# A change to a kernel

A Trainium2 kernel in raw Bass. Each change is traced through the code before it is run; then its result is given, and at the end why.

## The inputs

From the reference program:

~~~python
D_MODEL = 1024
BATCH = 1
SEQ = 256
DEPTH = 2
N_ATTN = (DEPTH + 1) // 2
N_LRU = DEPTH // 2
N_DENSE = (DEPTH + 1) // 2
N_MOE = DEPTH // 2
N_HEADS = 8
HEAD_DIM = D_MODEL // N_HEADS // 2
V_DIM = 2 * HEAD_DIM
Q_BLOCK = 128
SCALE = HEAD_DIM ** -0.5
NEG_INF = -1e30
NUM_BUCKETS = 32
MAX_EXACT = NUM_BUCKETS // 2
MAX_DISTANCE = 128
D_RNN = 1280
N_LRU_BLOCKS = 10
LRU_BLOCK = D_RNN // N_LRU_BLOCKS
CONV_WIDTH = 4
LRU_C = 8.0
D_FF = 2816
N_EXPERTS = 8
TOP_K = 2
D_FF_EXPERT = 3584
NORM_EPS = 1e-6
SUBLN_EPS = 1e-5
kernel_name = "hybrid_diffattn_rglru_moe"
~~~

The reference program's inputs, by name, type and shape:

~~~text
x: float32 [1, 256, 1024]
norm_mix: float32 [2, 1024]
norm_ffn: float32 [2, 1024]
norm_final: float32 [1024]
rel_bias: float32 [32, 8]
attn_w_qkv: float32 [1, 1024, 3072]
attn_w_o: float32 [1, 1024, 1024]
attn_lambda_q1: float32 [1, 64]
attn_lambda_k1: float32 [1, 64]
attn_lambda_q2: float32 [1, 64]
attn_lambda_k2: float32 [1, 64]
attn_subln: float32 [1, 128]
lru_w_in: float32 [1, 1024, 2560]
lru_conv_w: float32 [1, 4, 1280]
lru_conv_b: float32 [1, 1280]
lru_gate_a_w: float32 [1, 10, 128, 128]
lru_gate_a_b: float32 [1, 1280]
lru_gate_x_w: float32 [1, 10, 128, 128]
lru_gate_x_b: float32 [1, 1280]
lru_lambda: float32 [1, 1280]
lru_w_out: float32 [1, 1280, 1024]
ffn_w_gate: float32 [1, 1024, 2816]
ffn_w_up: float32 [1, 1024, 2816]
ffn_w_down: float32 [1, 2816, 1024]
moe_router: float32 [1, 1024, 8]
moe_w_gate: float32 [1, 8, 1024, 3584]
moe_w_up: float32 [1, 8, 1024, 3584]
moe_w_down: float32 [1, 8, 3584, 1024]
~~~

## The kernel

This version passes the check below. Parts that the changes do not touch are left out, as marked.

~~~python
import math
from contextlib import ExitStack
import numpy as np
import concourse.bass as bass
from concourse import mybir
F32 = mybir.dt.float32
F32R = mybir.dt.float32r
BF16 = mybir.dt.bfloat16
I32 = mybir.dt.int32
ALU = mybir.AluOpType
ACT = mybir.ActivationFunctionType
AX_X = mybir.AxisListType.X
P = 128
# ... lines 14 to 19 left out
def build_trunk(nc, x, norm_mix, norm_ffn, norm_final, rel_bias, w_qkv, w_o, lq1, lk1, lq2, lk2, subln,
                w_in, conv_w, conv_b, ga_w, ga_b, gx_w, gx_b, lam_p, w_out,
                f_gate, f_up, f_down, router, m_gate, m_up, m_down, out):
    _, S, D = x.shape
    NB = S // P
    KC = D // P
    HEADS = rel_bias.shape[1]
# ... lines 27 to 30 left out
    LAM_INIT = 0.8 - 0.6 * math.exp(0.0)
# ... lines 32 to 34 left out
    E = m_gate.shape[1]
# ... lines 36 to 46 left out
    PIECE = 2048
# ... lines 48 to 53 left out
    static = []
    wq = w_qkv[0]
    for pair in range(HEADS // 2):
        static += [cols8(wq, 256 * pair), cols8(wq, D + 256 * pair)]
    P_V = len(static)
    for part in range(2):
# ... lines 60 to 93 left out
    XR, WR, HR = 3, 4, 4
# ... lines 95 to 97 left out
    def land_slot(n):
        return XR + n % WR if n < P_MOE else (n - P_MOE) % (XR + WR)
# ... lines 100 to 104 left out
    def half_slot(n):
        return n % HR if n < P_MOE else HALF[(n - P_MOE) % PASS]
# ... lines 107 to 128 left out
    with ExitStack() as ctx:
        def sb(name, shape, dt=F32):
            return ctx.enter_context(nc.sbuf_tensor(name, shape, dt))
        def sem(name):
            return ctx.enter_context(nc.semaphore(name))
        w_ring = sb("w_ring", [P, WR, PIECE])
        w_hi = sb("w_hi", [P, HR, PIECE], F32R)
        w_lo = sb("w_lo", [P, HR, PIECE], F32R)
        xres = sb("xres", [P, NB, D])
        hn = sb("hn", [P, NB, D])
# ... lines 139 to 143 left out
        ident = sb("ident", [P, P])
# ... lines 145 to 150 left out
        ss = small[:, 2:4]
        rstd = small[:, 4:6]
        nt = small[:, 6:8]
        lam_e = small[:, 10:12]
        ntmp = small[:, 12:14]
        sd = small[:, 8:10]
# ... lines 157 to 164 left out
        warm = small[:, 370:375]
# ... lines 166 to 181 left out
        gcol = small[:, 392:392 + 4 * KC]
        ss4 = small[:, 426:430].rearrange("p (b h) -> p b h", b=NB)
        sub_col = small[:, 392 + 4 * KC:393 + 4 * KC]
# ... lines 185 to 192 left out
        qT = work[:, 0:2048].rearrange("p (h t) -> p h t", h=HEADS)
        kT = work[:, 2048:4096].rearrange("p (h t) -> p h t", h=HEADS)
# ... lines 195 to 202 left out
        g_rows = work[0:4 * KC + 1, 10624:10752]
# ... lines 204 to 219 left out
        root_row = hn[:, 1, 0:S]
# ... lines 221 to 234 left out
        pair = work[:, 2240:2368].rearrange("p (b e f) -> p b e f", b=NB, e=E)
# ... lines 236 to 241 left out
        def land(n):
            s = land_slot(n)
            return x_ring[:, s, :] if s < XR else w_ring[:, s - XR, :]
# ... lines 245 to 247 left out
        ps = ctx.enter_context(nc.psum_tensor("ps", [P, 8, 512], F32))
# ... lines 249 to 257 left out
        landed = [sem(f"landed{s}") for s in range(XR + WR)]
        hi_ready, lo_ready, piece_used = sem("hi_ready"), sem("lo_ready"), sem("piece_used")
        in_x, in_table = [sem(f"in_x{b}") for b in range(NB)], sem("in_table")
        in_small, in_gain, in_lru, in_rel, rel_out = (sem("in_small"), sem("in_gain"),
                                                            sem("in_lru"), sem("in_rel"), sem("rel_out"))
        consts, late_consts = sem("consts"), sem("late_consts")
        dve_link, act_link, pool_link = sem("dve_link"), sem("act_link"), sem("pool_link")
        x_ready, sq_ready, var_ready, root_ready, hn_ready = (sem("x_ready"), sem("sq_ready"), sem("var_ready"),
                                                              sem("root_ready"), sem("hn_ready"))
        xt_ps, xt_hi_ok, xt_lo_ok = sem("xt_ps"), sem("xt_hi_ok"), sem("xt_lo_ok")
        prm_ps, prm_ok, rel_row_ok = sem("prm_ps"), sem("prm_ok"), sem("rel_row_ok")
        in_rows, sub_ok, osq_ok = sem("in_rows"), sem("sub_ok"), sem("osq_ok")
        lam_dot, lam_exp, decay_exp, decay_in = sem("lam_dot"), sem("lam_exp"), sem("decay_exp"), sem("decay_in")
        q_out, k_out, v_out_a, v_out_d = sem("q_out"), sem("k_out"), sem("v_out_a"), sem("v_out_d")
# ... lines 272 to 287 left out
        ys_hi, ys_lo, sc_ps, sc_ok, out_done = sem("ys_hi"), sem("ys_lo"), sem("sc_ps"), sem("sc_ok"), sem("out_done")
        member_ok, slot_ps, slot_ok, ys_ok = sem("member_ok"), sem("slot_ps"), sem("slot_ok"), sem("ys_ok")
        slot_link, col_ok, y_done = sem("slot_link"), sem("col_ok"), sem("y_done")
        last_ok = sem("last_ok")
# ... lines 292 to 318 stand in the diff
                if n == P_IN - 3:
                    sp.wait_ge(on_ready, 4)
                    sp.dma_start(gain[:, :], norm_ffn[1:2, :].to_broadcast([P, D])).then_inc(in_gain, 16)
                    sp.dma_start(wga, ga_w[0].rearrange("n d e -> d n e")).then_inc(in_lru, 16)
                    sp.dma_start(wgx, gx_w[0].rearrange("n d e -> d n e")).then_inc(in_lru, 16)
                load(n, static[n])
            sp.wait_ge(y_ok, 4)
# ... lines 326 to 332 stand in the diff
            with nc.sync.If(total > E):
                with nc.sync.Fori(E, total) as p:
                    e = nc.sync.value_load(small[0:1, bass.ds(p + (312 - E), 1)].bitcast(I32), min_val=0,
                                           max_val=E - 1)
                    for j, src in enumerate(expert_pieces(e)):
                        load(P_MOE + j, src, uses=p)
            sp.wait_ge(rows_in_x, total * 16 + (INIT - 16))
# ... lines 340 to 346 stand in the diff
        def _(pool):
            nc.gpsimd.memset(ident[:, :], 0.0).then_inc(pool_link, 1)
            nc.gpsimd.memset(tri[:, :], 0.0).then_inc(pool_link, 1)
            pool.wait_ge(pool_link, 2)
            nc.gpsimd.affine_select(out=ident[:, :], in_=ident[:, :], compare_op=ALU.not_equal, fill=1.0,
                                    base=0, pattern=[[-1, P]], channel_multiplier=1).then_inc(consts, 1)
            with nc.allow_non_contiguous_dma(reason="small parameters"):
# ... lines 354 to 356 left out
                for k, (src, n) in enumerate(rows):
# ... lines 358 to 361 left out
                nc.gpsimd.tensor_scalar(relT, relT, 1.0 / SCALE, None, ALU.mult).then_inc(rel_scaled, 1)
                pool.wait_ge(rel_scaled, 1)
                buckets = [bucket_of(n, BUCKETS, BUCKETS // 2, 128) for n in range(S)]
                single = BUCKETS // 2
                nc.gpsimd.tensor_copy(rel_row[:, P - 1:P - 1 + single], relT[:, 0:single])
                for k in range(single, BUCKETS):
                    n0, n1 = P - 1 + buckets.index(k), P - 1 + S - buckets[::-1].index(k)
                    ins = nc.gpsimd.tensor_copy(rel_row[:, n0:n1], relT[:, k:k + 1].to_broadcast([HEADS, n1 - n0]))
# ... lines 370 to 372 left out
                for k, a in enumerate((lq1, lk1, lq2, lk2)):
                    pool.dma_start(lamv[:, k, :], a[0:1, :].to_broadcast([P, HD])).then_inc(in_small, 16)
                pool.dma_start(rw[:, :, :], router[0].rearrange("(c p) e -> p c e", p=P)).then_inc(in_small, 16)
            pool.wait_ge(rel_out, 16)
            skew = bass.AP(rel_scratch.tensor, 0, [[1, P], [3 * P, HEADS], [1, S]])
# ... lines 378 to 388 left out
            nc.gpsimd.iota(spare_row, pattern=[[1, 1]], base=1 + S, channel_multiplier=1,
# ... lines 390 to 397 left out
            pool.wait_ge(in_gain, 16)
            for k, (b, o) in enumerate(H_PARTS):
                pool.wait_ge(x_ready, 10 + k)
# ... lines 401 to 407 stand in the diff
                pool.wait_ge(slot_ok, p + 2)
                nc.gpsimd.sem_inc(pool_go, 1)
                nc.gpsimd.indirect_dma_start(out=fetched, out_offset=None, in_=h_rows[:, :],
                                             in_offset=bass.IndirectOffsetOnAxis(ap=fetch_rows, axis=0),
                                             ).then_inc(rows_in_h, 16)
            def add_back(p):
# ... lines 414 to 417 left out
                nc.gpsimd.indirect_dma_start(out=x_rows[:, :],
                                             out_offset=bass.IndirectOffsetOnAxis(ap=add_rows, axis=0),
                                             in_=y_rows, in_offset=None, compute_op=ALU.add).then_inc(rows_in_x, 16)
# ... lines 421 to 430 left out
            for half in range(2):
                o = slice(512 * half, 512 * half + 512)
                pool.wait_ge(sc_ok, 1 + 2 * half)
                nc.gpsimd.tensor_tensor(hn[:, 0, o], xres[:, 0, o], gain[:, o], ALU.mult).then_inc(xg_ok, 1)
        @block.scalar
        def _(act):
            links = [0]
            done = [0]
            def copy(out, in_):
                return nc.scalar.activation(out, in_, ACT.Copy)
            def hi_upto(n):
                while done[0] <= n:
                    k = done[0]
                    act.wait_ge(landed[land_slot(k)], 16 * landings(k))
                    if k >= half_back(k):
                        act.wait_ge(piece_used, k - half_back(k) + 1)
# ... lines 447 to 457 stand in the diff
                if t:
                    act.wait_ge(x_ready, 4 * (t - 1) + (2 + 2 * b if t == 3 else 3 + b))
                else:
                    act.wait_ge(in_x[b], 16)
                if (t, b) == (3, 1):
                    act.wait_ge(sq_ready, 2 * t + 1)
                nc.scalar.activation(row_squares if t == 3 else hn[:, b, :], xres[:, b, :], ACT.Square,
                                     accum_out=ss[:, b:b + 1]).then_inc(sq_ready, 1)
            def xt_gain(g, chunks, banks, count):
                for c in chunks:
                    act.wait_ge(xt_ps, count + c + 1)
                    o = 256 * (c // len(banks))
                    nc.scalar.activation(xt_hi[:, c, :], ps[:, banks[c % len(banks)], o:o + 256], ACT.Copy,
                                         scale=gcol[:, g + c:g + c + 1]).then_inc(xt_hi_ok, 1)
            def root(t):
                act.wait_ge(var_ready, t + 1)
                nc.scalar.activation(sd, nt, ACT.Sqrt).then_inc(root_ready, 1)
            def xt_sub(count, banks, c0):
                for j, b in enumerate(banks):
                    act.wait_ge(xt_ps, count + j + 1)
                    nc.scalar.activation(xt_hi[:, c0 + 2 * j:c0 + 2 * j + 2, :].rearrange("p c t -> p (c t)"), ps[:, b, :],
                                         ACT.Copy, scale=sub_col).then_inc(xt_hi_ok, 1)
            def exps(h):
                act.wait_ge(masked, 4 * (h + 1))
                for c in range(2):
                    for b in range(2):
                        seg = ex[:, h % 2, c, 256 * (1 - b):256 + 128 * (1 - b)]
                        k = 2 * c + b
                        nc.scalar.activation(seg, seg, ACT.Exp, bias=mx[:, h % 2, k:k + 1], scale=-1.0,
                                             accum_out=es[:, h % 2, k:k + 1]).then_inc(exp_done, 1)
            def aT_out(h):
                act.wait_ge(t_done, h + 1)
                copy(aT[h], ps[:, 2, 0:384]).then_inc(aT_ok, 1)
            def o_square(j):
# ... lines 492 to 504 stand in the diff
                                     ACT.Sqrt).then_inc(oroot, 1)
            def second_hi(m):
                if m == 0:
# ... lines 508 to 542 stand in the diff
            aT_out(1)
            hi_upto(9)
# ... lines 545 to 551 stand in the diff
            aT_out(3)
            hi_upto(11)
            exps(5)
            aT_out(4)
            hi_upto(12)
            exps(6)
            v_evac(P_V + 1, 0, 6)
            aT_out(5)
            exps(7)
            o_square(0)
            o_square(1)
# ... lines 563 to 568 stand in the diff
            hi_upto(14)
            o_square(2)
            o_square(3)
            head_root(1)
# ... lines 573 to 579 stand in the diff
            hi_upto(P_FFN + 2)
            root(1)
            def aT_split_hi(k, subs):
                act.wait_ge(ft, k + 1)
                b = k % 2
                copy(aT_hi[:, 0:subs, P * b:P * b + P],
                     ps[:, 2 + b, 0:P * subs].rearrange("p (s t) -> p s t", s=subs)).then_inc(fh, 1)
            for i in range(FC + 1):
# ... lines 588 to 593 left out
                act.wait_ge(piece_used, f_gate_at(i) + (1 if last else 2))
                if i == 0:
                    act.wait_ge(rstd_ok, 2)
                for b in range(NB):
                    cols = 256 if last else CW
                    nc.scalar.activation(act_f[:, b, 0:cols], ps[:, b, 0:cols], ACT.Silu,
                                         scale=rstd[:, b:b + 1]).then_inc(fs, 1)
# ... lines 601 to 611 left out
            def recurrence_gates(j):
# ... lines 613 to 625 left out
                for m in range(2):
                    b = 2 * j + m
                    nc.scalar.activation(rt[:, b, :], ra[:, b, :], ACT.Tanh,
                                         scale=decay[:, b:b + 1]).then_inc(t_ok, 1)
# ... lines 630 to 636 left out
            for g in range(2):
                n0, n1 = g * RB // 2, (g + 1) * RB // 2
                nc.scalar.activation(hs[:, n0:n1, :], rt[:, n0:n1, :], ACT.Sqrt, scale=-1.0).then_inc(sqt_ok, 1)
            hi_upto(P_IN + RB - 1)
            for b in range(RB):
                nc.scalar.activation(ra[:, b, :], ra[:, b, :], ACT.Exp, scale=decay2[:, b:b + 1]).then_inc(a_ok, 1)
            act.wait_ge(sqt_ok, 2)
            def gelu(j):
                pair = gate[:, 2 * j:2 * j + 2, :]
                act.wait_ge(gate_raw, j + 1)
                nc.scalar.activation(pair, pair, ACT.Gelu_apprx_tanh).then_inc(gelu_ok, 1)
            def y_high(j):
                act.wait_ge(y_ok, j + 1)
                copy(yT_hi[:, 2 * j:2 * j + 2, :], gate[:, 2 * j:2 * j + 2, :]).then_inc(yh_ok, 1)
# ... lines 651 to 667 left out
            copy(xtf[:, 0:4, 0:P], ps[:, 0, :].rearrange("p (c t) -> p c t", c=4)).then_inc(xtf_a, 1)
            square_sum(3, 0)
            act.wait_ge(xt_ps, 30)
            copy(xtf[:, 0:4, P:S], ps[:, 6, :].rearrange("p (c t) -> p c t", c=4)).then_inc(xtf_a, 1)
# ... lines 672 to 687 left out
            def expert(p, final=False):
# ... lines 689 to 713 left out
                if not isinstance(p, int):
# ... lines 715 to 717 left out
                    nc.scalar.activation(y_rows, ps[:, D0:D0 + 2, :].rearrange("p a n -> p (a n)"), ACT.Copy,
                                         scale=slot_cur[:, 1:2]).then_inc(ys_ok, 1)
# ... lines 720 to 755 left out
            def y_high_rows(half):
                act.wait_ge(y_done, half + 1)
                nc.scalar.activation(y_hi[:, 512 * half:512 * half + 512], ps[:, D0 + half, :], ACT.Copy,
                                     scale=slot_cur[:, 1:2]).then_inc(ys_hi, 1)
            def out_squares(half, b):
                o = slice(512 * half, 512 * half + 512)
                act.wait_ge(sc_ok, NB * half + b + 1)
                nc.scalar.activation(squares[:, b, o], xres[:, b, o], ACT.Square, scale=D ** -0.5,
                                     accum_out=ss4[:, b, half:half + 1]).then_inc(sq_ready, 1)
# ... lines 765 to 771 left out
            act.wait_ge(rstd_ok, 5)
            for half in range(2):
                o = slice(512 * half, 512 * half + 512)
                act.wait_ge(xg_ok, 4 + half)
                nc.scalar.activation(hn[:, 0, o], hn[:, 0, o], ACT.Copy, scale=rstd[:, 0:1]).then_inc(out_ok, 1)
            for half in range(2):
                o = slice(512 * half, 512 * half + 512)
                act.wait_ge(out_ok, half + 1)
                act.dma_start(out[0, 0:P, o], hn[:, 0, o]).then_inc(out_done, 16)
        @block.vector
        def _(dve):
# ... lines 783 to 785 left out
            def link(ins):
                links[0] += 1
                ins.then_inc(dve_link, 1)
                dve.wait_ge(dve_link, links[0])
            def lo_upto(n):
                while done[0] <= n:
                    k = done[0]
                    dve.wait_ge(hi_ready, k + 1)
                    V.tensor_tensor(w_lo[:, half_slot(k), :], land(k), w_hi[:, half_slot(k), :].bitcast(F32),
                                    ALU.subtract).then_inc(lo_ready, 1)
                    done[0] += 1
            def rsqrt(out, var, root_of, tmp, last=None):
                link(V.reciprocal(out, root_of))
                link(V.scalar_tensor_tensor(tmp, out, -0.5, out, ALU.mult, ALU.mult))
                link(V.tensor_tensor(tmp, tmp, var, ALU.mult))
                if last is None:
                    link(V.scalar_tensor_tensor(out, tmp, 1.5, out, ALU.add, ALU.mult))
                else:
                    V.scalar_tensor_tensor(out, tmp, 1.5, out, ALU.add, ALU.mult).then_inc(rstd_ok, 1)
                    dve.wait_ge(rstd_ok, last)
            def variance(t):
                dve.wait_ge(sq_ready, 2 * t + 2)
                V.tensor_scalar(nt, ss, 1.0 / D, 1e-6, ALU.mult, ALU.add).then_inc(var_ready, 1)
            def inverse_root(t):
                dve.wait_ge(var_ready, t + 1)
                dve.wait_ge(root_ready, t + 1)
                rsqrt(rstd, nt, sd, ntmp, t + 1)
            def norm(t, gains):
# ... lines 814 to 816 left out
                for b in range(NB):
                    V.scalar_tensor_tensor(hn[:, b, :], xres[:, b, :], rstd[:, b:b + 1], gain[:, :],
                                           ALU.mult, ALU.mult).then_inc(hn_ready, 1)
            def xt_gain(g, chunks, banks, count):
                for c in chunks:
                    dve.wait_ge(xt_hi_ok, count + c + 1)
                    o = 256 * (c // len(banks))
                    V.scalar_tensor_tensor(xt_lo[:, c, :], ps[:, banks[c % len(banks)], o:o + 256],
                                           gcol[:, g + c:g + c + 1], xt_hi[:, c, :].bitcast(F32),
                                           ALU.mult, ALU.subtract).then_inc(xt_lo_ok, 1)
            def xt_sub(count, banks, c0):
                for j, b in enumerate(banks):
                    dve.wait_ge(xt_hi_ok, count + j + 1)
                    chunks = slice(c0 + 2 * j, c0 + 2 * j + 2)
                    V.scalar_tensor_tensor(xt_lo[:, chunks, :].rearrange("p c t -> p (c t)"), ps[:, b, :], sub_col,
                                           xt_hi[:, chunks, :].rearrange("p c t -> p (c t)").bitcast(F32),
                                           ALU.mult, ALU.subtract).then_inc(xt_lo_ok, 1)
            def mask(h):
# ... lines 835 to 839 left out
                for c in range(2):
                    for b in range(2):
                        n0, n1 = 256 * (1 - b), 256 + 128 * (1 - b)
                        k = 2 * c + b
                        V.tensor_tensor_reduce(out=ex[:, h % 2, c, n0:n1], in0=ps[:, 4 + c, n0:n1],
                                               in1=bias[:, h, P * (b + 1) - 1::-1], scale=-SCALE, scalar=3e38, op0=ALU.add,
                                               op1=ALU.min, accum_out=mx[:, h % 2, k:k + 1]).then_inc(masked, 1)
            def mix(h):
                dve.wait_ge(exp_done, 4 * (h + 1))
                r, e, s, m = er[:, h], ex[:, h % 2], es[:, h % 2], ratio[:, h % 2]
                link(V.reciprocal(r, s))
                link(V.scalar_tensor_tensor(m, s[:, 0:2], neg_lam, r[:, 2:4], ALU.mult, ALU.mult))
# ... lines 852 to 863 stand in the diff
                    return oss[:, i, 8 * k:8 * k + 8]
                def by_head(a):
                    return a.rearrange("p (h b) -> p h b", b=NB)
                link(V.tensor_tensor(by_head(st(3)), inv, inv, ALU.mult))
                for j in range(2):
                    dve.wait_ge(osq_ok, 2 * k + j + 1)
                    link(V.tensor_reduce(st(2)[:, 4 * j:4 * j + 4], o_sq[:, 4 * j:4 * j + 4, :], axis=AX_X, op=ALU.add))
                link(V.scalar_tensor_tensor(st(0), st(2), 1.0 / VD, st(3), ALU.mult, ALU.mult))
                V.tensor_scalar(st(0), st(0), 1e-5, None, ALU.add).then_inc(ovar, 1)
                dve.wait_ge(oroot, k + 1)
                rsqrt(st(2), st(0), st(1), st(3))
                link(V.tensor_tensor(by_head(st(2)), by_head(st(2)), inv, ALU.mult))
                for j in range(2):
                    V.tensor_tensor(o_pair[:, 2 * k + j, :].rearrange("p (n e) -> p n e", n=4),
                                    ps[:, O_BANKS[2 * k + j], :].rearrange("p (n e) -> p n e", n=4),
                                    st(2)[:, 4 * j:4 * j + 4].unsqueeze(2).to_broadcast([P, 4, VD]),
                                    ALU.mult).then_inc(on_ready, 1)
            def add_to_x(bank, b, half):
                xs = xres[:, b, 512 * half:512 * half + 512]
                V.tensor_tensor(xs, xs, ps[:, bank, :], ALU.add).then_inc(x_ready, 1)
            def second_lo(m):
                dve.wait_ge(hi_ready if m else w1_hi, 1 + m)
                V.tensor_tensor(head_cols(w_lo[:, half_slot(1), :], m), head_cols(land(1), m),
# ... lines 887 to 918 stand in the diff
            for k in range(2):
                V.tensor_tensor_reduce(out=lamj, in0=lamv[:, 2 * k, :], in1=lamv[:, 2 * k + 1, :], scale=1.0, scalar=0.0,
                                       op0=ALU.mult, op1=ALU.add, accum_out=lam_e[:, k:k + 1]).then_inc(lam_dot, 1)
                dve.wait_ge(lam_dot, k + 1)
            k_evac(3, 1)
            mask(1)
            dve.wait_ge(lam_exp, 1)
# ... lines 926 to 931 stand in the diff
            dve.wait_ge(prm_ps, 1)
            V.tensor_copy(prm, ps[:, 7, 0:8 * RB]).then_inc(prm_ok, 1)
            dve.wait_ge(prm_ok, 1)
            link(V.tensor_scalar(lt[:, 0, :], lamp, -1.0, None, ALU.mult))
            V.tensor_tensor(lt[:, 0, :], lt[:, 0, :], lamp, ALU.max).then_inc(dl_ok, 1)
            k_evac(5, 2)
# ... lines 938 to 947 stand in the diff
            mask(5)
            mix(4)
            lo_upto(10)
# ... lines 951 to 953 left out
            v_evac(P_V + 1, 0, 7)
# ... lines 955 to 959 left out
            dve.wait_ge(sub_ok, 1)
            xt_sub(8, (4, 5), 0)
            v_evac(P_V + 3, 1, 1)
# ... lines 963 to 967 left out
            dve.wait_ge(piece_used, P_WO + 3)
# ... lines 969 to 973 left out
            dve.wait_ge(piece_used, P_FFN)
# ... lines 975 to 979 left out
            def aT_split_lo(k, subs):
                dve.wait_ge(fh, k + 1)
                b = k % 2
                V.tensor_tensor(aT_lo[:, 0:subs, P * b:P * b + P],
                                ps[:, 2 + b, 0:P * subs].rearrange("p (s t) -> p s t", s=subs),
                                aT_hi[:, 0:subs, P * b:P * b + P].bitcast(F32), ALU.subtract).then_inc(fl, 1)
# ... lines 986 to 999 left out
            for i in range(FC + 1):
# ... lines 1001 to 1009 left out
                dve.wait_ge(piece_used, up_end)
                for b in range(NB):
                    cols = 256 if last else CW
                    dve.wait_ge(fs, 2 * i + b + 1)
                    V.scalar_tensor_tensor(act_f[:, b, 0:cols], ps[:, 2 + b, 0:cols], rstd[:, b:b + 1],
# ... lines 1015 to 1023 left out
            xt_gain(G_MIX1, range(4), L_BANKS, 20)
            dve.wait_ge(piece_used, P_IN)
            add_to_x(7, 1, 1)
            xt_gain(G_MIX1, range(4, 8), L_BANKS, 20)
            variance(2)
            inverse_root(2)
            V.memset(xb[:, :, 0:3], 0.0).then_inc(xb_zero, 1)
# ... lines 1031 to 1040 stand in the diff
            for j in range(RB // 2):
                dve.wait_ge(piece_used, P_IN + j + 1)
                if j:
                    dve.wait_ge(xc_ok, j)
                    times_root(xb[:, :, 3:3 + S], bank_pair(j % 2)).then_inc(xb_ok, 1)
                else:
                    link(V.tensor_tensor(xb[:, 0, 3:3 + S], ps[:, 0, 0:S], root_row, ALU.mult))
                    V.tensor_tensor(xb[:, 1, 3:3 + S], ps[:, 7, 0:S], root_row, ALU.mult).then_inc(xb_ok, 1)
# ... lines 1049 to 1052 left out
                for m in range(2):
                    b = 2 * j + m
                    V.tensor_scalar(xc[:, j % 2, m, :], xb[:, m, 3:3 + S], cvw[:, 3, b:b + 1], cvb[:, b:b + 1],
                                    ALU.mult, ALU.add).then_inc(dve_link, 1)
                links[0] += 2
                dve.wait_ge(dve_link, links[0])
                for tap in range(3):
                    for m in range(2):
                        b = 2 * j + m
                        ins = V.scalar_tensor_tensor(xc[:, j % 2, m, :], xb[:, m, tap:tap + S], cvw[:, tap, b:b + 1],
                                                     xc[:, j % 2, m, :], ALU.mult, ALU.add)
# ... lines 1064 to 1076 left out
            def scans(n0, n1):
                for n in range(n0, n1):
                    V.tensor_tensor_scan(hs[:, n, :], ra[:, n, :], ix[:, n, :], 0.0, ALU.mult,
                                         ALU.add).then_inc(dve_link, 1)
                    links[0] += 1
                dve.wait_ge(dve_link, links[0])
            def y_product(j):
                pair = gate[:, 2 * j:2 * j + 2, :]
                dve.wait_ge(gelu_ok, j + 1)
                V.tensor_tensor(pair, pair, hs[:, 2 * j:2 * j + 2, :], ALU.mult).then_inc(y_ok, 1)
            def y_low(j):
                dve.wait_ge(yh_ok, j + 1)
                V.tensor_tensor(yT_lo[:, 2 * j:2 * j + 2, :], gate[:, 2 * j:2 * j + 2, :],
                                yT_hi[:, 2 * j:2 * j + 2, :].bitcast(F32), ALU.subtract).then_inc(yl_ok, 1)
# ... lines 1091 to 1214 left out
            def expert(p, final=False):
# ... lines 1216 to 1243 left out
                def slots_in(bank, count):
# ... lines 1245 to 1247 left out
                    V.scalar_tensor_tensor(slot_next[:, 0:1], ps[:, bank, 0:1], -1.0, spare, ALU.add,
                                           ALU.add).then_inc(slot_link, 1)
# ... lines 1250 to 1266 left out
                if not final:
                    V.tensor_copy(member[:, :, 1:2], combs[:, :, bass.ds(p + 1, 1)]).then_inc(member_ok, 1)
                    V.tensor_copy(g_cur.unsqueeze(2), slots[:, :, bass.ds(p + 1, 1)]).then_inc(col_ok, 1)
# ... lines 1270 to 1278 left out
                if final:
                    dve.wait_ge(oht_ps, 1)
                    V.tensor_copy(onehotT, ps[:, TB, 0:S]).then_inc(oht_ok, 1)
# ... lines 1282 to 1305 left out
                if not final:
                    for j, b in enumerate((GB + 1, UB + 1)):
                        dve.wait_ge(gat_hi, p * 2 + (2 + j + 1))
                        V.tensor_tensor(xt_lo[:, 4 * j:4 * j + 4, 0:P], ps[:, b, :].rearrange("p (c t) -> p c t", c=4),
                                        xt_hi[:, 4 * j:4 * j + 4, 0:P].bitcast(F32), ALU.subtract).then_inc(gat_lo, 1)
# ... lines 1311 to 1319 left out
            for half in range(2):
                o = slice(512 * half, 512 * half + 512)
                dve.wait_ge(ys_hi, half + 1)
                V.scalar_tensor_tensor(y_lo[:, o], ps[:, D0 + half, :], slot_cur[:, 1:2], y_hi[:, o].bitcast(F32),
                                       ALU.mult, ALU.subtract).then_inc(ys_lo, 1)
                if half == 0:
                    dve.wait_ge(x_back, 16)
                for b in range(NB):
                    dve.wait_ge(sc_ps, NB * half + b + 1)
                    V.tensor_tensor(xres[:, b, o], xres[:, b, o], ps[:, NB * half + b, :], ALU.add).then_inc(sc_ok, 1)
            dve.wait_ge(sq_ready, 2 * 4 + 4)
            V.scalar_tensor_tensor(nt.unsqueeze(2), ss4[:, :, 0:1], 1e-6, ss4[:, :, 1:2], ALU.add,
# ... lines 1332 to 1338 stand in the diff
                                       ALU.mult, ALU.mult).then_inc(hn_ready, 1)
        @block.tensor
        def _(pe):
            T = nc.tensor
            def mm3(acc, xh, xl, wh, wl, start, stop, weights_stay=False):
                terms = ((xh, wh), (xl, wh), (xh, wl))
                for k, (a, b) in enumerate(terms):
                    stationary, moving = (b, a) if weights_stay else (a, b)
                    ins = T.matmul(acc, stationary, moving, start=start and k == 0, stop=stop and k == 2)
                return ins
            def piece(n):
                pe.wait_ge(lo_ready, n + 1)
                return w_hi[:, half_slot(n), :], w_lo[:, half_slot(n), :]
            def project8(n, bank, xt_from=None, each=2):
                wh, wl = (w.rearrange("p (c n) -> p c n", c=KC) for w in piece(n))
                for m in range(2):
                    for c in range(KC):
                        if xt_from is not None and m == 0 and c % each == 0:
                            pe.wait_ge(xt_lo_ok, xt_from + c // each + 1)
                        ins = mm3(ps[:, bank, 256 * m:256 * m + 256], xt_hi[:, c, :], xt_lo[:, c, :],
                                  wh[:, c, P * m:P * m + P], wl[:, c, P * m:P * m + P], c == 0, c == KC - 1, True)
                ins.then_inc(piece_used, 1)
            def project4(n, banks, half, cs=range(4), xt_from=None):
# ... lines 1362 to 1369 left out
                if 3 in cs:
                    ins.then_inc(piece_used, 1)
            def down(n, banks, ah, al, subs, first, last, bank_free=None):
# ... lines 1373 to 1381 left out
                ins.then_inc(piece_used, 1)
            def down_bank(n, bank, k, ah, al, subs, last):
# ... lines 1384 to 1388 left out
                ins.then_inc(piece_used if last else sum_ps, 1)
# ... lines 1390 to 1407 left out
            def keep_warm(bank, n):
                for _ in range(n):
                    T.matmul(ps[:, bank, :], xt_hi[:, 0, 0:P], xt_hi[:, 0:2, :], start=True, stop=True)
            def scores(h):
                if h:
                    pe.wait_ge(masked, 4 * h)
                pe.wait_ge(q_out, h // 2 + 1)
                pe.wait_ge(k_out, h // 2 + 1)
                for c in range(2):
                    rows = slice(HD * c, HD * c + HD)
                    T.matmul(ps[:, 4 + c, 0:256], qT[rows, h, P:S], kT[rows, h, 0:S], start=True, stop=True)
                    ins = T.matmul(ps[:, 4 + c, 256:384], qT[rows, h, 0:P], kT[rows, h, 0:P], start=True, stop=True)
                ins.then_inc(s_done, 1)
            def turn(h):
# ... lines 1422 to 1424 left out
                for k in range(3):
                    ins = T.transpose(ps[:, 2, P * k:P * k + P], ex[:, h % 2, 0, P * k:P * k + P], ident[:, :])
                ins.then_inc(t_done, 1)
            def values(h):
                pe.wait_ge(aT_ok, h + 1)
                e, a = slice(VD * h, VD * h + VD), aT[h]
                bank, o = O_BANKS[h // 2], 256 * (h % 2)
                T.matmul(ps[:, bank, o:o + P], a[:, 256:384], v[:, 0, e], start=True, stop=True)
# ... lines 1433 to 1479 stand in the diff
            turn(0)
            scores(2)
            pe.wait_ge(k_out, 2)
            project8(5, 1)
            turn(1)
            scores(3)
            pe.wait_ge(q_out, 3)
            project8(6, 0)
            turn(2)
            scores(4)
            pe.wait_ge(k_out, 3)
            project8(7, 1)
# ... lines 1492 to 1500 left out
            pe.wait_ge(q_out, 4)
            pe.wait_ge(k_out, 4)
            project4(P_V + 2, (0, 1), 0, range(2))
            pe.wait_ge(v_out_a, 1)
            pe.wait_ge(v_out_d, 1)
# ... lines 1506 to 1515 left out
            pe.wait_ge(v_out_a, 2)
            pe.wait_ge(v_out_d, 2)
# ... lines 1518 to 1527 left out
            for b, bank in enumerate((6, 7)):
# ... lines 1529 to 1535 left out
                else:
                    ins.then_inc(piece_used, 1)
# ... lines 1538 to 1543 left out
            def narrow(n, banks, cs=range(KC)):
# ... lines 1545 to 1550 left out
                if KC - 1 in cs:
                    ins.then_inc(piece_used, 1)
# ... lines 1553 to 1856 left out
~~~

## The check

Each version is built for the chip and then run in the instruction-level simulator with its race detector on. The run must end, and the outputs must be finite and agree with the reference within bounds. A version can fail by a data race, a semaphore race, a deadlock, NaN or inf, wrong values, a read of memory that it has not written, or a refusal by the build. The simulator fills memory that was never written with NaN and refuses most reads of bytes that still belong to an earlier tile.

## Change 1, to the kernel above

~~~diff
--- before.py
+++ after.py
@@ -292,27 +292,28 @@
         rows_in_h, rows_in_x, x_back = sem("rows_in_h"), sem("rows_in_x"), sem("x_back")
         pool_go = sem("pool_go")
         xg_ok, out_ok = sem("xg_ok"), sem("out_ok")
-        hn_b1 = sem("hn_b1")
+        root0_ps, in_g1 = sem("root0_ps"), sem("in_g1")
         w1_hi, w1_lo = sem("w1_hi"), sem("w1_lo")
         sroot_ps, sroot_ok = sem("sroot_ps"), sem("sroot_ok")
         root_ps, gate_raw, ixs_ok = sem("root_ps"), sem("gate_raw"), sem("ixs_ok")
-        in_w0, w0_hi, w0_lo, rel_scaled = sem("in_w0"), sem("w0_hi"), sem("w0_lo"), sem("rel_scaled")
+        in_w0 = [sem(f"in_w0_{k}") for k in range(2)]
+        w0_hi, w0_lo, rel_scaled = sem("w0_hi"), sem("w0_lo"), sem("rel_scaled")
         in_g, g_ps, gcol_ok, rw_ok = sem("in_g"), sem("g_ps"), sem("gcol_ok"), sem("rw_ok")
         sum_ps, rstd_ok, hcol_lo = sem("sum_ps"), sem("rstd_ok"), sem("hcol_lo")
         INIT = 32
+        W0_PARTS = ((0, 2), (2, 4), (4, 8))
         block = ctx.enter_context(nc.Block())
         @block.sync
         def _(sp):
-            for b in range(NB):
-                sp.dma_start(xres[:, b, :], x[0, b * P:(b + 1) * P, :]).then_inc(in_x[b], 16)
+            sp.dma_start(xres[:, 0, :], x[0, 0:P, :]).then_inc(in_x[0], 16)
             def load(n, src, uses=0):
                 if n >= WR:
                     sp.wait_ge(lo_ready, uses * PASS + (n - land_back(n) + 1))
                 dst = land(n)[:, 0:src.shape[1] * src.shape[2]]
                 sp.dma_start(dst.rearrange("p (c n) -> p c n", c=src.shape[1]), src).then_inc(landed[land_slot(n)], 16)
-            for part in range(2):
-                sp.dma_start(land(0)[:, 1024 * part:1024 * part + 1024].rearrange("p (c n) -> p c n", c=4),
-                             static[0][:, 4 * part:4 * part + 4, :]).then_inc(landed[land_slot(0)] if part else in_w0, 16)
+            for part, (c0, c1) in enumerate(W0_PARTS):
+                sp.dma_start(land(0)[:, 256 * c0:256 * c1].rearrange("p (c n) -> p c n", c=c1 - c0),
+                             static[0][:, c0:c1, :]).then_inc(landed[land_slot(0)] if part == 2 else in_w0[part], 16)
             for n in range(1, WR):
                 load(n, static[n])
             for n in range(WR, P_MOE):
@@ -326,7 +327,7 @@
             with nc.sync.Fori(0, E) as p:
                 for j, src in enumerate(expert_pieces(p)):
                     load(P_MOE + j, src, uses=p)
-            sp.wait_ge(hn_ready, 3)
+            sp.wait_ge(hn_ready, 2)
             sp.dma_start(gain[:, :], norm_final.rearrange("(a n) -> a n", a=1).to_broadcast([P, D])).then_inc(in_gain, 16)
             sp.wait_ge(route_ok, 1)
             total = nc.sync.value_load(passes.bitcast(I32), min_val=E, max_val=E + XP)
@@ -340,7 +341,7 @@
             sp.dma_start(xres[:, :, :], x_rows[0:S, :].rearrange("(b p) n -> p b n", p=P)).then_inc(x_back, 16)
             for half in range(2):
                 o = slice(512 * half, 512 * half + 512)
-                sp.wait_ge(hn_ready, 4 + half)
+                sp.wait_ge(hn_ready, 3 + half)
                 sp.dma_start(out[0, P:S, o], hn[:, 1, o]).then_inc(out_done, 16)
             sp.wait_ge(out_done, 16 * 2 * NB)
         @block.gpsimd
@@ -401,7 +402,7 @@
                 nc.gpsimd.tensor_tensor(hn[:, b, o], xres[:, b, o], gain[:, o], ALU.mult).then_inc(xg_ok, 1)
             pool.dma_start(x_rows[0:S, :].rearrange("(b p) n -> p b n", p=P), xres[:, :, :]).then_inc(rows_in_x, 16)
             pool.dma_start(x_rows[S:S + P, :], xres[:, 0, :]).then_inc(rows_in_x, 16)
-            pool.wait_ge(hn_ready, 3)
+            pool.wait_ge(hn_ready, 2)
             pool.dma_start(h_rows[0:S, :].rearrange("(b p) n -> p b n", p=P), hn[:, :, :]).then_inc(rows_in_h, 16)
             pool.dma_start(h_rows[S:S + P, :], hn[:, 0, :]).then_inc(rows_in_h, 16)
             def fetch(p):
@@ -447,11 +448,7 @@
                     copy(w_hi[:, half_slot(k), :], land(k)).then_inc(hi_ready, 1)
                     done[0] += 1
             def square_sums(t):
-                if t:
-                    nc.scalar.activation(warm[:, t:t + 1], nt[:, 0:1], ACT.Sqrt)
-                else:
-                    act.wait_ge(consts, 1)
-                    nc.scalar.activation(warm[:, 0:1], ident[:, 0:1], ACT.Sqrt)
+                nc.scalar.activation(warm[:, t:t + 1], nt[:, 0:1], ACT.Sqrt)
                 for b in range(NB):
                     square_sum(t, b)
             def square_sum(t, b):
@@ -492,13 +489,11 @@
                 act.wait_ge(o_done, 2 * j + 2)
                 nc.scalar.activation(o_sq[:, 4 * (j % 2):4 * (j % 2) + 4, :].rearrange("p n e -> p (n e)"),
                                      ps[:, O_BANKS[j], :], ACT.Square).then_inc(osq_ok, 1)
-            def q_evac(n, k):
+            def v_evac(n, part, bank):
+                act.wait_ge(rstd_ok, 1)
                 act.wait_ge(piece_used, n + 1)
-                copy(qT[:, 2 * k:2 * k + 2, :], ps[:, 0:2, 0:256] if k == 0 else
-                     ps[:, 0, :].rearrange("p (h t) -> p h t", h=2)).then_inc(q_out, 1)
-            def v_evac(n, part, bank):
-                act.wait_ge(piece_used, n + 1)
-                copy(v[:, 0, 512 * part:512 * part + 512], ps[:, bank, :]).then_inc(v_out_a, 1)
+                nc.scalar.activation(v[:, 0, 512 * part:512 * part + 512], ps[:, bank, :], ACT.Copy,
+                                     scale=rstd[:, 0:1]).then_inc(v_out_a, 1)
             def head_root(k):
                 act.wait_ge(ovar, k + 1)
                 nc.scalar.activation(oss[:, 1, 8 * k:8 * k + 8], oss[:, 0, 8 * k:8 * k + 8],
@@ -508,35 +503,37 @@
                     act.wait_ge(landed[land_slot(1)], 16)
                 copy(head_cols(w_hi[:, half_slot(1), :], m), head_cols(land(1), m)).then_inc(hi_ready if m else w1_hi, 1)
             def first_hi(part):
-                o = slice(1024 * part, 1024 * part + 1024)
-                act.wait_ge(landed[land_slot(0)] if part else in_w0, 16)
-                copy(w_hi[:, half_slot(0), o], land(0)[:, o]).then_inc(hi_ready if part else w0_hi, 1)
-            for k, a in enumerate((norm_mix, norm_ffn)):
-                act.dma_start(g_rows[2 * KC * k:2 * KC * k + 2 * KC, :],
-                              a.rearrange("t (c p) -> (t c) p", p=P)).then_inc(in_g, 16)
-            act.dma_start(g_rows[4 * KC:4 * KC + 1, :], subln[0:1, :]).then_inc(in_g, 16)
-            square_sums(0)
-            root(0)
+                o = slice(256 * W0_PARTS[part][0], 256 * W0_PARTS[part][1])
+                act.wait_ge(landed[land_slot(0)] if part == 2 else in_w0[part], 16)
+                copy(w_hi[:, half_slot(0), o], land(0)[:, o]).then_inc(hi_ready if part == 2 else w0_hi, 1)
+            act.dma_start(g_rows[0:2 * KC, :], norm_mix.rearrange("t (c p) -> (t c) p", p=P)).then_inc(in_g, 16)
+            act.dma_start(xres[:, 1, :], x[0, P:S, :]).then_inc(in_x[1], 16)
+            act.dma_start(g_rows[2 * KC:4 * KC, :], norm_ffn.rearrange("t (c p) -> (t c) p", p=P)).then_inc(in_g1, 16)
+            act.dma_start(g_rows[4 * KC:4 * KC + 1, :], subln[0:1, :]).then_inc(in_g1, 16)
+            act.wait_ge(consts, 1)
+            nc.scalar.activation(warm[:, 0:1], ident[:, 0:1], ACT.Sqrt)
+            square_sum(0, 0)
+            act.wait_ge(gcol_ok, 1)
+            xt_gain(0, range(1), range(KC), 0)
             first_hi(0)
-            act.wait_ge(gcol_ok, 1)
-            xt_gain(0, range(4), range(KC), 0)
+            xt_gain(0, range(1, 2), range(KC), 0)
             first_hi(1)
+            xt_gain(0, range(2, 4), range(KC), 0)
+            first_hi(2)
             done[0] = 1
             xt_gain(0, range(4, KC), range(KC), 0)
             second_hi(0)
+            root(0)
             second_hi(1)
             done[0] = 2
             hi_upto(3)
-            q_evac(0, 0)
             hi_upto(5)
-            q_evac(2, 1)
             hi_upto(6)
             exps(0)
             act.wait_ge(lam_dot, 2)
             nc.scalar.activation(lam_e, lam_e, ACT.Exp).then_inc(lam_exp, 1)
             hi_upto(7)
             exps(1)
-            q_evac(4, 2)
             aT_out(0)
             hi_upto(8)
             exps(2)
@@ -545,7 +542,6 @@
             exps(3)
             act.wait_ge(dl_ok, 1)
             nc.scalar.activation(lt[:, 1, :], lt[:, 0, :], ACT.Exp, scale=-1.0).then_inc(de_ok, 1)
-            q_evac(6, 3)
             aT_out(2)
             hi_upto(10)
             exps(4)
@@ -563,6 +559,7 @@
             hi_upto(13)
             aT_out(6)
             head_root(0)
+            act.wait_ge(sub_ok, 1)
             xt_sub(8, (4, 5), 0)
             aT_out(7)
             v_evac(P_V + 3, 1, 0)
@@ -573,7 +570,7 @@
             hi_upto(15)
             xt_sub(10, (2, 5), 4)
             hi_upto(P_FFN + 1)
-            act.wait_ge(gcol_ok, 1)
+            act.wait_ge(gcol_ok, 2)
             xt_gain(G_FFN0, range(4), X_BANKS, 12)
             square_sums(1)
             xt_gain(G_FFN0, range(4, 8), X_BANKS, 12)
@@ -852,12 +849,20 @@
                 V.scalar_tensor_tensor(e[:, 0, 0:256], e[:, 1, 0:256], m[:, 1:2], e[:, 0, 0:256], ALU.mult, ALU.add)
                 V.scalar_tensor_tensor(e[:, 0, 256:384], e[:, 1, 256:384], m[:, 0:1], e[:, 0, 256:384],
                                        ALU.mult, ALU.add).then_inc(probs, 1)
+            def times_root(out, pair):
+                return V.tensor_tensor(out, pair, root_row.unsqueeze(1).to_broadcast([P, 2, S]), ALU.mult)
+            def bank_pair(bank):
+                return ps[:, bank, :].rearrange("p (n t) -> p n t", n=2)
             def k_evac(n, k):
                 dve.wait_ge(piece_used, n + 1)
-                V.tensor_copy(kT[:, 2 * k:2 * k + 2, :], ps[:, 1 if k else 2, :].rearrange("p (h t) -> p h t", h=2)).then_inc(k_out, 1)
+                times_root(kT[:, 2 * k:2 * k + 2, :], bank_pair(1 if k else 2)).then_inc(k_out, 1)
+            def q_evac(n, k):
+                dve.wait_ge(piece_used, n + 1)
+                times_root(qT[:, 2 * k:2 * k + 2, :], bank_pair(6 if k == 1 else 0) if k else ps[:, 0:2, 0:256]).then_inc(q_out, 1)
             def v_evac(n, part, bank):
                 dve.wait_ge(piece_used, n + 1)
-                V.tensor_copy(v[:, 1, 512 * part:512 * part + 512], ps[:, bank, :]).then_inc(v_out_d, 1)
+                V.tensor_scalar(v[:, 1, 512 * part:512 * part + 512], ps[:, bank, :], rstd[:, 1:2], None,
+                                ALU.mult).then_inc(v_out_d, 1)
             def head_norm(k):
                 inv = er[:, 4 * k:4 * k + 4, 0:2]
                 def st(i):
@@ -887,32 +892,39 @@
                                 head_cols(w_hi[:, half_slot(1), :].bitcast(F32), m),
                                 ALU.subtract).then_inc(lo_ready if m else w1_lo, 1)
             def first_lo(part):
-                o = slice(1024 * part, 1024 * part + 1024)
-                dve.wait_ge(hi_ready if part else w0_hi, 1)
+                o = slice(256 * W0_PARTS[part][0], 256 * W0_PARTS[part][1])
+                dve.wait_ge(hi_ready if part == 2 else w0_hi, 1 if part == 2 else part + 1)
                 V.tensor_tensor(w_lo[:, half_slot(0), o], land(0)[:, o], w_hi[:, half_slot(0), o].bitcast(F32),
-                                ALU.subtract).then_inc(lo_ready if part else w0_lo, 1)
+                                ALU.subtract).then_inc(lo_ready if part == 2 else w0_lo, 1)
             dve.wait_ge(g_ps, 1)
-            V.tensor_copy(gcol, ps[:, 6, 0:4 * KC]).then_inc(gcol_ok, 1)
-            V.tensor_scalar(sub_col, ps[:, 6, 4 * KC:4 * KC + 1], 1.0 - LAM_INIT, None, ALU.mult).then_inc(sub_ok, 1)
-            dve.wait_ge(sq_ready, 2)
-            V.tensor_scalar(nt, ss, 1.0 / D, 1e-6, ALU.mult, ALU.add).then_inc(var_ready, 1)
-            dve.wait_ge(var_ready, 1)
-            dve.wait_ge(root_ready, 1)
-            rsqrt(rstd, nt, sd, ntmp, 1)
-            V.tensor_scalar(hn[:, 0, :], xres[:, 0, :], rstd[:, 0:1], None, ALU.mult).then_inc(hn_ready, 1)
-            V.tensor_scalar(hn[:, 1, :], xres[:, 1, :], rstd[:, 1:2], None, ALU.mult).then_inc(hn_b1, 1)
+            V.tensor_copy(gcol[:, 0:2 * KC], ps[:, 7, 256:256 + 2 * KC]).then_inc(gcol_ok, 1)
+            dve.wait_ge(in_x[1], 16)
+            V.tensor_tensor_reduce(out=hn[:, 1, :], in0=xres[:, 1, :], in1=xres[:, 1, :], scale=1.0, scalar=0.0,
+                                   op0=ALU.mult, op1=ALU.add, accum_out=ss[:, 1:2]).then_inc(sq_ready, 1)
+            dve.wait_ge(gcol_ok, 1)
+            xt_gain(0, range(1), range(KC), 0)
             first_lo(0)
-            dve.wait_ge(gcol_ok, 1)
-            xt_gain(0, range(4), range(KC), 0)
+            xt_gain(0, range(1, 2), range(KC), 0)
             first_lo(1)
+            xt_gain(0, range(2, 4), range(KC), 0)
+            first_lo(2)
             done[0] = 1
             xt_gain(0, range(4, KC), range(KC), 0)
+            variance(0)
             second_lo(0)
+            inverse_root(0)
             second_lo(1)
             done[0] = 2
+            dve.wait_ge(root0_ps, 1)
+            link(V.tensor_copy(root_row, ps[:, 3, 0:S]))
+            q_evac(0, 0)
+            dve.wait_ge(g_ps, 2)
+            V.tensor_copy(gcol[:, 2 * KC:4 * KC], ps[:, 7, 2 * KC:4 * KC]).then_inc(gcol_ok, 1)
+            V.tensor_scalar(sub_col, ps[:, 7, 4 * KC:4 * KC + 1], 1.0 - LAM_INIT, None, ALU.mult).then_inc(sub_ok, 1)
             lo_upto(3)
             k_evac(1, 0)
             lo_upto(4)
+            q_evac(2, 1)
             mask(0)
             lo_upto(5)
             dve.wait_ge(in_small, 16 * 5)
@@ -926,6 +938,7 @@
             link(V.scalar_tensor_tensor(neg_lam, lam_e[:, 1:2], -LAM_INIT, lam_e[:, 0:1], ALU.add, ALU.subtract))
             mix(0)
             lo_upto(6)
+            q_evac(4, 2)
             mask(2)
             mix(1)
             lo_upto(7)
@@ -938,10 +951,11 @@
             mask(3)
             mix(2)
             lo_upto(8)
+            q_evac(6, 3)
             mask(4)
             mix(3)
             lo_upto(9)
-            dve.wait_ge(gcol_ok, 1)
+            dve.wait_ge(gcol_ok, 2)
             V.tensor_tensor(rw[:, :, :], rw[:, :, :], gcol[:, G_FFN1:G_FFN1 + KC].unsqueeze(2).to_broadcast([P, KC, E]),
                             ALU.mult).then_inc(rw_ok, 1)
             k_evac(7, 3)
@@ -1031,10 +1045,6 @@
             dve.wait_ge(root_ps, 1)
             link(V.tensor_copy(root_row, ps[:, ROOTS, 0:S]))
             dve.wait_ge(xb_zero, 1)
-            def times_root(out, pair):
-                return V.tensor_tensor(out, pair, root_row.unsqueeze(1).to_broadcast([P, 2, S]), ALU.mult)
-            def bank_pair(bank):
-                return ps[:, bank, :].rearrange("p (n t) -> p n t", n=2)
             def gate_value(j):
                 dve.wait_ge(piece_used, P_IN + RB // 2 + j + 1)
                 times_root(gate[:, 2 * j:2 * j + 2, :], bank_pair(GATE_BANKS[j])).then_inc(gate_raw, 1)
@@ -1332,7 +1342,7 @@
                                    ALU.add).then_inc(var_ready, 1)
             inverse_root(4)
             dve.wait_ge(in_gain, 32)
-            dve.wait_ge(hn_ready, 3)
+            dve.wait_ge(hn_ready, 2)
             for half in range(2):
                 o = slice(512 * half, 512 * half + 512)
                 V.scalar_tensor_tensor(hn[:, 1, o], xres[:, 1, o], rstd[:, 1:2], gain[:, o],
@@ -1433,47 +1443,55 @@
                 T.matmul(ps[:, bank, o + P:o + 2 * P], a[:, 0:128], v[:, 0, e], start=True, stop=False)
                 T.matmul(ps[:, bank, o + P:o + 2 * P], a[:, 128:256], v[:, 1, e], start=False, stop=True).then_inc(o_done, 1)
             pe.wait_ge(consts, 1)
-            for _ in range(10):
-                T.matmul(ps[:, 0, 0:P], ident[:, :], ident[:, :], start=True, stop=True)
-            pe.wait_ge(in_g, 48)
-            T.transpose(ps[:, 6, 0:4 * KC + 1], g_rows, ident[0:4 * KC + 1, 0:4 * KC + 1]).then_inc(g_ps, 1)
-            for _ in range(8):
+            for _ in range(11):
                 T.matmul(ps[:, 0, 0:P], ident[:, :], ident[:, :], start=True, stop=True)
             for b in range(NB):
-                pe.wait_ge(hn_b1 if b else hn_ready, 1)
-                if b == 0:
-                    pe.wait_ge(sub_ok, 1)
+                pe.wait_ge(in_x[b], 16)
                 for c in range(KC):
-                    ins = T.transpose(ps[:, c, P * b:P * b + P], hn[:, b, P * c:P * c + P], ident[:, :])
+                    if b == NB - 1 and c == KC - 1:
+                        pe.wait_ge(gcol_ok, 1)
+                        for _ in range(4):
+                            T.matmul(ps[:, 7, 256:256 + P], ident[:, :], ident[:, :], start=True, stop=True)
+                    ins = T.transpose(ps[:, c, P * b:P * b + P], xres[:, b, P * c:P * c + P], ident[:, :])
                     if b == NB - 1:
                         ins.then_inc(xt_ps, 1)
-            pe.wait_ge(w0_lo, 1)
-            for half in range(2):
-                if half:
+                if b == 0:
+                    pe.wait_ge(in_g, 16)
+                    T.transpose(ps[:, 7, 256:256 + 2 * KC], g_rows[0:2 * KC, :], ident[0:2 * KC, 0:2 * KC]).then_inc(g_ps, 1)
+            for part, (c0, c1) in enumerate(W0_PARTS):
+                if part == 2:
                     pe.wait_ge(lo_ready, 1)
+                else:
+                    pe.wait_ge(w0_lo, part + 1)
                 for m in range(2):
-                    for c in range(4 * half, 4 * half + 4):
+                    for c in range(c0, c1):
                         if m == 0:
                             pe.wait_ge(xt_lo_ok, c + 1)
                         o = slice(256 * c + P * m, 256 * c + P * m + P)
                         ins = mm3(ps[:, m, 0:256], xt_hi[:, c, :], xt_lo[:, c, :], w_hi[:, half_slot(0), o],
                                   w_lo[:, half_slot(0), o], c == 0, c == KC - 1, True)
             ins.then_inc(piece_used, 1)
+            pe.wait_ge(in_g1, 32)
+            pe.wait_ge(gcol_ok, 1)
+            T.transpose(ps[:, 7, 0:4 * KC + 1], g_rows, ident[0:4 * KC + 1, 0:4 * KC + 1]).then_inc(g_ps, 1)
             pe.wait_ge(w1_lo, 1)
             for m in range(2):
                 if m:
+                    pe.wait_ge(rstd_ok, 1)
+                    for b in range(NB):
+                        ins = T.matmul(ps[:, 3, P * b:P * b + P], rstd[:, b:b + 1].to_broadcast([P, P]), ident[:, :],
+                                       start=True, stop=True)
+                    ins.then_inc(root0_ps, 1)
                     pe.wait_ge(lo_ready, 2)
                 wh, wl = (head_cols(w[:, half_slot(1), :], m) for w in (w_hi, w_lo))
                 for c in range(KC):
                     ins = mm3(ps[:, 2, 256 * m:256 * m + 256], xt_hi[:, c, :], xt_lo[:, c, :], wh[:, c, :], wl[:, c, :],
                               c == 0, c == KC - 1, True)
             ins.then_inc(piece_used, 1)
-            pe.wait_ge(q_out, 1)
-            project8(2, 0)
+            project8(2, 6)
             scores(0)
             project8(3, 1)
             scores(1)
-            pe.wait_ge(q_out, 2)
             project8(4, 0)
             pe.wait_ge(in_rows, 16 * 8)
             T.transpose(ps[:, 7, 0:8 * RB], rows_in[0:8 * RB, :], ident[0:8 * RB, 0:8 * RB]).then_inc(prm_ps, 1)
~~~

### Trace

1. The hunks, in order:
 - Semaphores: `hn_b1` goes. `root0_ps` and `in_g1` arrive, `in_w0` becomes two, and `W0_PARTS` cuts piece 0 into chunks 0-1, 2-3 and 4-7.
 - sync: only `xres[:,0]` loads there; piece 0 lands in three DMAs; the `hn_ready` waits become 2 and 3+half.
 - gpsimd: `hn_ready` 3 becomes 2.
 - scalar: `square_sums` loses its t=0 branch, `q_evac` goes, `v_evac` scales by `rstd`, `g_rows` loads in parts, `xres[:,1]` loads here, the opening is reordered, and waits on `sub_ok` and `gcol_ok` 2 appear.
 - vector: `times_root`/`bank_pair` move up. `q_evac` and `k_evac` multiply by `root_row`, `v_evac` by `rstd`. One square sum, the split `gcol` and the root copy are new.
 - vector, late: final `hn_ready` wait 2.
 - tensor: raw `xres` is transposed, gain transposes go to bank 7, the root goes to bank 3, piece 2 goes to bank 6.

2. Piece 0 arrival. Parts 0 and 1 raise `in_w0[0]` and `in_w0[1]`, part 2 raises `landed[land_slot(0)]`, each by 16, with one DMA per semaphore. Columns are 0:512, 512:1024 and 1024:2048, so the 2048 are covered. ACT raises `w0_hi` to 1, then 2, then `hi_ready` to 1; DVE waits `part + 1`, then 1; PE waits `w0_lo` 1, 2, then `lo_ready` 1. Every count matches.

3. Gain rows. The first DMA fills rows 0:16 under `in_g` 16. The other two fill 16:32 and 32 under `in_g1`, whose only wait is the full 32. The first transpose reads rows 0:16 only and the second reads all 33 after both waits. No row is read before it lands.

4. Does bank 7 suffer a collision between PE writes and the DVE gain copy? The gain transpose goes to columns 256:272 after block 0. PE then writes banks 0..6 for block 1 while DVE reads bank 7. Before chunk 7 stands `pe.wait_ge(gcol_ok, 1)`, raised by that copy, so the four warm matmuls over 256:384 come after the read. Their start flag clears bits of the bank, not data, per the Trainium skill's PSUM page, so block 0 of chunk 7 survives in 0:128.

5. The second gain transpose writes bank 7, columns 0:33. By then PE has waited `xt_lo_ok` to 8, which needs the ACT read and the DVE read of chunk 7. DVE copies 16:32 and column 32 after `g_ps` 2. The next printed writer of bank 7 is the `prm` transpose, after `scores(0)` has waited `k_out` 1; that increment is on `k_evac(1, 0)`, later than both reads in DVE's queue, which the skill describes as strict FIFO. Ordered.

6. Accumulation of piece 0. m=0 uses bank 0 and m=1 uses bank 1, interleaved by part. Starts occur only at c=0 and stops at c=7, in different banks, so neither clears the other. Bank 0 is first written after `xt_lo_ok` 1, bank 1 after `xt_lo_ok` 2, when chunks 0 and 1 are consumed.

7. Square sums. ACT gives `ss[:,0]`, DVE gives `ss[:,1]`, both raising `sq_ready`. Can the wait be met by the wrong one? `variance(0)` waits 2, the sum of both, and ACT's next square comes only in `square_sums(1)`. The DVE form with scale 1.0, multiply and add matches the `lam_e` dot product, and `1.0 / D` follows in `variance`. Closed.

8. The root row. `rstd` broadcast as stationary against `ident` gives out[p,t] = rstd[t], for b=0 in 0:128 and b=1 in 128:256 of bank 3. Chunk 3 was consumed by `xt_lo_ok` 8. PE waits `rstd_ok` 1 and DVE waits `root0_ps`. `root_row` is `hn[:,1,0:S]`, where DVE earlier wrote squares; DVE waited `sq_ready` 2 since, and `link` completes the copy before `q_evac(0, 0)`. The last user is `k_evac(7, 3)`; ACT's `square_sums(1)` writes `hn` after `x_ready`, from later DVE work. Aliases of `hn` on left-out lines cannot be judged.

9. Evacuation banks. Piece 0 is q in banks 0 and 1, read as `ps[:,0:2,0:256]`. Piece 2 is in bank 6, read by `bank_pair(6)`; pieces 4 and 6 in bank 0, read there. The removed `pe.wait_ge(q_out, 1)` and `(q_out, 2)` guarded banks 0 and 1. Bank 1 is next written by `project8(3, 1)`, behind `scores(0)` with its own `q_out` 1 wait; bank 0 by `project8(4, 0)`, later still. `project8(5, 1)` has `k_out` 2, `project8(6, 0)` has `q_out` 3.

10. Does moving q to DVE close a cycle? First trip: DVE `inverse_root(0)` needs ACT `root(0)`, which needs only `variance(0)`; `root0_ps` needs `w1_lo` and `rstd_ok`, both earlier on DVE; `q_evac(0, 0)` needs `piece_used` 1. `g_ps` 2 was issued before the root. Then `q_evac(2, 1)` needs `piece_used` 3, so `lo_ready` 3, given by `lo_upto(3)`.

11. Middle and last trips. `q_evac(4, 2)` needs 5, and `project8(4, 0)` needs `lo_ready` 5 (`lo_upto(4)`) behind `scores(1)`, which needs `masked` 4. `scores(2)` then has `q_out` 2, `k_out` 2 and `masked` 8. `q_evac(6, 3)` needs 7: `project8(6, 0)` needs `lo_ready` 7, from `lo_upto(6)`, `q_out` 3 and `scores(3)` with `masked` 12, all earlier on DVE. ACT's `hi_upto(8)` needs `piece_used` 5 and `hi_upto(10)` needs 7. No cycle.

12. Deferred scale: q and k get rstd along tokens in the free dimension, v gets it per partition, block 0 on ACT and block 1 on DVE. ACT waits `rstd_ok` 1 and DVE did inside `rsqrt`. `inverse_root(1)` rewrites `rstd` only after ACT's `root(1)`, which follows its v copies. Gain stays in `gcol`. The algebra equals the old normalisation.

13. `hn_ready` formerly counted 1+2+2; it is now 2+2. The waits 2 and 3+half fit. The `gcol_ok` 2 waits precede the G_FFN0 reads on ACT and the `rw` multiply on DVE; `sub_ok` is waited by both readers.

14. Forecast: no fault stands. The riskiest new access is the bank 7 sharing of gain columns and chunk 7, closed by `pe.wait_ge(gcol_ok, 1)`; after it comes `root_row` in `hn`, closed by `link` and the `sq_ready` wait. What remains is unseen aliasing.

Verdict before the run: it passes the check (chance of passing: 83 in 100).

### Result

The version passed the check. It also gave the right result on a Trainium2 chip.

## Why change 1 passed

A near version failed with a data race:

~~~text
PsumBankConflict: PSUM bank conflict (core 0): DVE READ(ps) and the earlier PE WRITE(ps) both use PSUM bank 7, partitions 0-31, and nothing orders them: the earlier instruction is PE instruction #28 and engine DVE is only synchronized with PE instructions through #20.
Prior Instruction I-3680 :  PE Matmult out=[dt.float32@ps_set+3712:[[4096, 128], [1, 128]]] in=[dt.float32@ident_set:[[128, 128], [1, 128]], dt.float32@xres_set+1920:[[2048, 128], [1, 128]]] start_tensor_calc=True stop_tensor_calc=True is_transpose=True tile_size=(128, 128) tile_position=(0, 0)  update:S[xt_ps]++1
[cut]
~~~

From that version to this one:

~~~diff
--- before.py
+++ after.py
@@ -1449,4 +1449,8 @@
                 pe.wait_ge(in_x[b], 16)
                 for c in range(KC):
+                    if b == NB - 1 and c == KC - 1:
+                        pe.wait_ge(gcol_ok, 1)
+                        for _ in range(4):
+                            T.matmul(ps[:, 7, 256:256 + P], ident[:, :], ident[:, :], start=True, stop=True)
                     ins = T.transpose(ps[:, c, P * b:P * b + P], xres[:, b, P * c:P * c + P], ident[:, :])
                     if b == NB - 1:
@@ -1455,6 +1459,4 @@
                     pe.wait_ge(in_g, 16)
                     T.transpose(ps[:, 7, 256:256 + 2 * KC], g_rows[0:2 * KC, :], ident[0:2 * KC, 0:2 * KC]).then_inc(g_ps, 1)
-            for _ in range(4):
-                T.matmul(ps[:, 6, 256:256 + P], ident[:, :], ident[:, :], start=True, stop=True)
             for part, (c0, c1) in enumerate(W0_PARTS):
                 if part == 2:
~~~

The easiest place to break is PSUM bank 7. PE puts the gain transpose in columns 256:272, and DVE copies them with `V.tensor_copy(gcol[:, 0:2 * KC], ps[:, 7, 256:256 + 2 * KC])`. PE meanwhile runs on through block 1, whose chunk 7 lands in columns 128:256 of the same bank. The columns are disjoint, but the deciding rule, from the message and from the Trainium skill's PSUM page, goes by bank and quadrant. `pe.wait_ge(gcol_ok, 1)` before that transpose makes PE wait for the copy.

The near version lacked that wait, and its four fillers went to bank 6 later. Its message shows an `is_transpose=True` write at `ps_set+3712`, which is 7 × 512 + 128, from `xres_set+1920`, which is 1024 + 896: block 1, chunk 7. PE #20 is 11 warm matmuls, 8 block-0 transposes and the gain transpose that raises `g_ps`; #28 is eight further on. The DVE read is not named but is likely the `gcol` copy, which waits only on `g_ps` 1.

The four fillers now in bank 7 stand behind the same wait. They overwrite columns 256:384, whose gains are already copied, and in the rest of the bank they clear bits, not data. The near version on a chip: not run. The skill says such an overlap raises `PSUM_COLLISION`.

The trace in hindsight. The forecast was right. Step 4 decided it: it named bank 7, the DVE copy, the last transpose of block 1 and the wait between them, which is the pair the near run reports when the wait is missing. Step 9 gives no next writer for bank 6 after `q_evac(2, 1)`; `O_BANKS` is on a left-out line. Step 11 rests on `half_back`, also left out, though the printed `n % HR` with `HR` 4 gives the same 5 and 7. Step 8 left other uses of `hn` open. The pass, and the right result on the chip, settle these doubts for this version.

To carry over. When a small result is parked in unused columns of a PSUM bank that PE will write again, check that the other engine's read and each later PE write in that bank and quadrant are ordered, by PE waiting for the read or by the read waiting for the write, since the conflict goes by bank and quadrant and disjoint columns do not help.
